# A change to a kernel

A Trainium2 kernel in raw Bass. Each change is traced through the code before it is run; then its result is given, and at the end why.

## The inputs

From the reference program:

~~~python
D_MODEL = 1024
BATCH = 1
SEQ = 256
DEPTH = 1
SB_WIDTH = D_MODEL // 2
SB_HEAD_DIM = 64
SB_HEADS = SB_WIDTH // SB_HEAD_DIM
SB_BLOCK = 128
HGRN_WIDTH = D_MODEL // 2
HGRN_HEAD_DIM = 128
HGRN_HEADS = HGRN_WIDTH // HGRN_HEAD_DIM
HGRN_CHUNK = 64
N_EXPERTS = 32
TOP_K = 4
D_FF = D_MODEL
SWIGLU_ALPHA = 1.702
SWIGLU_LIMIT = 7.0
EXPERT_BLOCK = 128
DEEPNORM_ALPHA = (2 * DEPTH) ** 0.25
DEEPNORM_BETA = (8 * DEPTH) ** -0.25
LN_EPS = 1e-5
RMS_EPS = 1e-6
IN_SPLITS = (SB_WIDTH, SB_WIDTH, SB_WIDTH, HGRN_WIDTH, HGRN_WIDTH, HGRN_WIDTH, HGRN_WIDTH, D_MODEL, D_MODEL)
IN_WIDTH = sum(IN_SPLITS)
GRID_W = 64
HEAD_DIM = 64
NA_HEADS = D_MODEL // 256
NA_WIDTH = NA_HEADS * HEAD_DIM
NA_KR_MAX = 8
NA_KC = 16
MLA_HEADS = D_MODEL // 128
MLA_NOPE = 64
MLA_ROPE = 32
MLA_V = 64
MLA_Q_RANK = 384
MLA_KV_RANK = 256
MLA_WIDTH = MLA_HEADS * MLA_V
ROPE_THETA = 10000.0
Q_BLOCK = 128
CONV_WIDTH = D_MODEL // 4
CONV_K = 3
D_MIX = NA_WIDTH + MLA_WIDTH + CONV_WIDTH
EPS = 1e-6
def setup_inputs(seed=0):
    out = dict(first_inputs(seed))
    for name, value in second_inputs(seed + 1).items():
        if name != "x":
            out[name + "_2"] = value
    return out
def setup_inputs(seed=0):
    import zlib
    import numpy as np
    out = dict(_drawn_inputs(seed))
    spreads = {}
    factors = {'hgrn_lb_logits': 8.0,
     'hgrn_norm_g': 6.514,
     'router_b': 6.779,
     'expert_b_up': 8.0,
     'expert_b_down': 8.0,
     'norm1_g_2': 3.602,
     'norm2_g_2': 3.8,
     'na_q_g_2': 8.0,
     'na_k_g_2': 8.0,
     'na_rpb_2': 8.0,
     'mla_q_a_g_2': 8.0,
     'mla_kv_a_g_2': 4.115,
     'mla_qn_g_2': 8.0,
     'mla_kn_g_2': 8.0,
     'mla_qr_g_2': 8.0,
     'mla_kr_g_2': 8.0,
     'conv_b_2': 64.0,
     'out_norm_g_2': 3.978}
    for name, (base, spread) in spreads.items():
        noise = np.random.default_rng([zlib.crc32(name.encode()), seed]).standard_normal(out[name].shape)
        drawn = base * np.exp(spread * noise) if base else spread * noise
        out[name] = __import__('jax').numpy.asarray(drawn.astype(out[name].dtype))
    for name, factor in factors.items():
        out[name] = (out[name] * factor).astype(out[name].dtype)
    return out
~~~

## The kernel

This version passes the check below. Parts that the changes do not touch are left out, as marked.

~~~python
from contextlib import ExitStack
import numpy as np
import concourse.bass as bass
from concourse import mybir
F32 = mybir.dt.float32
I32 = mybir.dt.int32
U32 = mybir.dt.uint32
R32 = mybir.dt.float32r
ALU = mybir.AluOpType
ACT = mybir.ActivationFunctionType
AX = mybir.AxisListType
P = 128
T = 256
TT = T // P
D = 1024
KD = D // P
CH = 256
SLOTS = 12
EARLY = 6
RING1 = 4
# ... lines 21 to 27 left out
E = 32
# ... lines 29 to 33 left out
PER = 12
# ... lines 35 to 38 left out
NA = 4
# ... lines 40 to 45 left out
ROWS, at = {}, 0
for name, n in (("lb", 8), ("hnorm", 4), ("convw", 6), ("convb", 2), ("onorm", 8), ("n1", 8), ("n2", 8),
                ("bada", 48), ("cqg", 3), ("ckvg", 2), ("naq", 1), ("nak", 1), ("c", 8), ("q96", 1), ("k96", 1)):
    ROWS[name] = at
    at += n
NROWS = at
SHIFT1, SCALE1, GATE1, SHIFT2, SCALE2, GATE2 = range(0, 48, 8)
# ... lines 53 to 55 left out
def act_copy(nc, out, x):
    return nc.scalar.activation(out, x, ACT.Copy)
# ... lines 58 to 61 left out
    def link(ins):
        c[1] += 1
        ins.then_inc(c[0], 1)
        eng.wait_ge(c[0], c[1])
# ... lines 66 to 68 left out
    def link(ins):
        c[0] += 1
        assert c[0] <= per
        ins.then_inc(sem, 1)
        eng.wait_ge(sem, base + c[0])
# ... lines 74 to 105 left out
def first_chunks(a):
# ... lines 107 to 109 left out
    for kind, c in FIRST:
# ... lines 111 to 113 left out
        else:
            w = tiled[{"in": "w_in", "ada": "w_ada_2", "out": "w_out"}[kind]]
            c = IN_ORDER[c] if kind == "in" else c
            out.append((w[:, :, c * CH:(c + 1) * CH], 8, CH))
    return out
def last_chunks(a):
# ... lines 120 to 122 left out
    for c0, n in ((768, CH), (1024, CH), (1280, 160), (0, CH), (256, CH)):
# ... lines 124 to 127 left out
    for c0 in (512, 1440, 1440 + CH, 1440 + 2 * CH):
        out.append((into[:, :, c0:c0 + CH], 8, CH))
    w = a["w_out_2"][0].rearrange("(k p) n -> p k n", p=P)
    for c in range(4):
        out.append((w[:, :, c * CH:(c + 1) * CH], 8, CH))
    w = a["w_gu_2"][0].rearrange("(k p) n -> p k n", p=P)
    for c in range(F2 // CH):
        for half in (0, F2):
            out.append((w[:, :, half + c * CH:half + (c + 1) * CH], 8, CH))
    w = a["w_down_2"][0].rearrange("(j k p) n -> j p k n", p=P, k=2)
    for c in range(KF2 // 2):
        out.append((w[c], 2, 1024))
    return out
COLUMN = {0: 768, 1: 1024, 2: 1280, 3: 0, 4: 256, 8: 512}
# ... lines 142 to 147 stand in the diff
L_CONV = 9
L_OUT = 12
L_GU = 16
L_DOWN = 38
N_LAST = 49
def slot_first(k, i, kt, n):
    kind, c = FIRST[i]
    return k.ring[:, OUT_SLOT + c if kind == "out" else i % RING1, 0:kt * n].rearrange("p (k n) -> p k n", k=kt)
def slot_last(k, i, kt, n):
    return k.ring[:, LATE[i % len(LATE)], 0:kt * n].rearrange("p (k n) -> p k n", k=kt)
def load_first(k, sp, lo, hi):
    for i in range(lo, min(hi, N_FIRST)):
        src, kt, n = k.first[i]
        if i >= RING1:
            kind, c = FIRST[i - RING1]
            if kind == "ada":
                sp.wait_ge(k.ada_step, c // 2 + 1)
            elif kind == "in":
                sp.wait_ge(k.w_low1, 2 * c + 2)
        kind = FIRST[i][0]
        sp.dma_start(slot_first(k, i, kt, n), src).then_inc(k.out_in if kind == "out" else k.first_in[i % RING1], 16)
def first_arrived(k, eng, kind, c):
# ... lines 170 to 172 left out
    else:
        eng.wait_ge(k.first_in[i % RING1], 16 * (i // RING1 + 1))
    _, kt, n = k.first[i]
    return slot_first(k, i, kt, n)
def high_half(nc, k, act, n):
    kind, c, half = SPLITS[n]
    w = first_arrived(k, act, kind, c).rearrange("p k n -> p (k n)")
    if n >= 4:
        act.wait_ge(k.half_used, n - 3)
    act_copy(nc, k.whi1[:, n % 4, :], w[:, half * 1024:(half + 1) * 1024]).then_inc(k.w_high1, 1)
def low_half(nc, k, dve, n):
    kind, c, half = SPLITS[n]
    i = FIRST.index((kind, c))
    _, kt, cols = k.first[i]
    w = slot_first(k, i, kt, cols).rearrange("p k n -> p (k n)")
    dve.wait_ge(k.w_high1, n + 1)
    nc.vector.tensor_tensor(k.wlo1[:, n % 4, :], w[:, half * 1024:(half + 1) * 1024],
                            k.whi1[:, n % 4, :].bitcast(F32), ALU.subtract).then_inc(k.w_low1, 1)
# ... lines 191 to 193 left out
PASSES = ((0, 0), (0, 1), (1, 0))
# ... lines 195 to 201 left out
        last = nc.tensor.matmul(k.ps[g:g + 32, 7, :].rearrange("p (s n) -> p s n", s=2),
                                k.cwin[:, q, 31 - pair:63 - pair], w[:, :, q, :], start=(pair == 0 and q < 4),
                                stop=(pair == N_ADA - 1 and q >= 4), skip_group_check=True)
# ... lines 205 to 208 left out
        last = nc.tensor.matmul(k.ps[:, 6, m * 32:(m + 1) * 32], k.ada_acc[:, m * P:(m + 1) * P], k.pick[:, :],
                                start=True, stop=True)
# ... lines 211 to 233 left out
def transpose_tokens(nc, k, out, x, first, n, wait=None):
    for t in range(TT):
        if wait is not None:
            wait(t)
        for j in range(n):
            last = nc.tensor.transpose(out[:, j * T + t * P:j * T + (t + 1) * P],
                                       x[:, t, (first + j) * P:(first + j + 1) * P], k.ident[:, :])
    return last
# ... lines 242 to 248 left out
def first_mix(nc, k, a):
    sem = k.sem
# ... lines 251 to 255 left out
    o_done, o_copied, on_ready, turned = (sem(n) for n in ("hg_out", "hg_copied", "hg_normed", "hg_turned"))
# ... lines 257 to 269 left out
    with k.ctx_block("first_mix") as blk:
        @blk.sync
        def _(sp):
            for half in range(2):
# ... lines 274 to 280 stand in the diff
            sp.dma_start(k.b_up[:, :], a["expert_b_up"][0]).then_inc(k.bias_in, 16)
            load_first(k, sp, RING1, FIRST.index(("branch", 0)) + RING1)
            for dst, src in k.broadcasts:
                sp.dma_start(dst, src).then_inc(k.bcast_in, 16)
        @blk.gpsimd
        def _(pool):
            link = chain(k, pool, "pool")
            link(nc.gpsimd.memset(k.ident[:, :], 0.0))
            nc.gpsimd.affine_select(out=k.ident[:, :], in_=k.ident[:, :], compare_op=ALU.not_equal, fill=1.0,
# ... lines 290 to 302 left out
            for l, n in enumerate(LEVELS):
# ... lines 304 to 314 left out
        def _(pe):
# ... lines 316 to 332 left out
            def z(g):
# ... lines 334 to 337 left out
                for b in range(2):
# ... lines 339 to 341 left out
                    last = nc.tensor.matmul(k.ps[:, bank, T:T + P], key[:, P:T], q[:, P:T], start=False, stop=False,
                                            skip_group_check=True)
                last.then_inc(z_done, 1)
            def keep_sums(g):
                pe.wait_ge(lk_ready, g + 1)
                for b in range(2):
                    bank, lk = pair[g % 2][b], k.lk[g % 2]
                    nc.tensor.matmul(k.ps[:, bank, 0:T], k.tri[:, :], lk[:, b, 0:T], start=False, stop=False,
                                     skip_group_check=True)
                    nc.tensor.matmul(k.ps[:, bank, P:T], k.ones[:, :], lk[:, b, T:T + P], start=False, stop=False,
                                     skip_group_check=True)
                    last = nc.tensor.matmul(k.ps[:, bank, T:T + P], k.tri[:, :], lk[:, b, T:T + P], start=False, stop=True,
                                            skip_group_check=True)
# ... lines 355 to 377 left out
            def chunk_half(i, half):
# ... lines 379 to 382 left out
                xs = (k.xhi, k.xlo)
# ... lines 384 to 403 left out
            for i in range(N_IN):
                for half in range(2):
# ... lines 406 to 434 left out
                    if at == (20, 1):
                        pe.wait_ge(on_ready, 1)
                        pe.wait_ge(o_evac, 3)
                        transpose_tokens(nc, k, k.flat[:, 1536:2560], k.on, 0, HEADS).then_inc(turned, 1)
# ... lines 439 to 441 left out
        def _(act):
            def evacuate(i):
# ... lines 444 to 449 left out
                elif c in (6, 7):
                    act_copy(nc, k.hq[:, j:j + 2, :], two)
# ... lines 452 to 454 left out
                elif c in (2, 3):
                    ins = act_copy(nc, k.sbk[:, j:j + 2, :], two)
                elif c in (4, 5):
                    ins = act_copy(nc, k.sbv[:, :, (c - 4) * CH:(c - 3) * CH], two)
                elif c in (10, 11):
                    ins = act_copy(nc, k.hgv[:, :, (c - 10) * CH:(c - 9) * CH], two)
                elif c in (12, 13):
                    ins = act_copy(nc, k.hgs[:, j:j + 2, :], two)
                else:
                    g = k.gates[:, 2 * (c - 14):2 * (c - 14) + 2, :]
                    ins = nc.scalar.activation(g, two, ACT.Sigmoid) if i >= 18 else act_copy(nc, g, two)
# ... lines 466 to 469 left out
            def logs(g):
# ... lines 471 to 473 left out
                link(nc.scalar.activation(el, el, ACT.Exp, scale=-1.0))
                nc.scalar.activation(el, el, ACT.Ln, bias=1.0).then_inc(l_ready, 1)
            def exps(g):
                act.wait_ge(arg_ready, g + 1)
                nc.scalar.activation(k.wt[g % 2], k.wt[g % 2], ACT.Exp).then_inc(e_ready, 1)
            def squares(t):
                act.wait_ge(o_done, t + 1)
# ... lines 481 to 493 stand in the diff
                    nc.scalar.activation(k.sgq[:, :, :], k.fbuf[:, :, :], ACT.Ln).then_inc(lb_lf_ready, 1)
                if i in (6, 7, 10, 11):
                    decays({6: 0, 7: 1, 10: 2, 11: 3}[i])
# ... lines 497 to 500 left out
            for i in range(N_IN):
                if i + 1 < N_IN:
                    high_half(nc, k, act, 2 * i + 2)
                    high_half(nc, k, act, 2 * i + 3)
                if i:
                    later(i - 1)
                if i == 1:
                    act.wait_ge(cols_ready, 2)
                    nc.scalar.activation(k.cact[:, :], k.cols[:, ROWS["c"]:ROWS["c"] + KD], ACT.Sigmoid)
                    nc.scalar.activation(lb, k.lb[:, 8:12], ACT.Sigmoid).then_inc(lb_lf_ready, 1)
                if i == 7:
                    act.wait_ge(rows_turned, 2)
                    act_copy(nc, k.bupT[:, :], hg)
# ... lines 514 to 517 left out
                if i == 18:
                    act.wait_ge(sums, 1)
                    nc.scalar.activation(root, ss, ACT.Sqrt, bias=k.eps[:, 1:2], scale=1.0 / P).then_inc(roots, 1)
# ... lines 521 to 523 left out
                if i == N_IN - 1:
                    act.wait_ge(k.ada_step, N_ADA)
                    act_copy(nc, k.ada_acc[:, :], k.ps[:, 7, :]).then_inc(k.ada_copied, 1)
# ... lines 527 to 529 left out
        def _(dve):
# ... lines 531 to 548 left out
            def weights(step):
# ... lines 550 to 557 left out
                link(nc.vector.tensor_tensor(s, k.ident[:, :], hg[:, 448:449].to_broadcast([P, P]), ALU.mult))
                for l, n in enumerate(LEVELS):
# ... lines 560 to 578 left out
            def out(g):
                dve.wait_ge(pv_done, g + 1)
                for b in range(2):
                    r = slice(64 * b, 64 * b + 64)
                    ins = nc.vector.tensor_copy(k.osbT[r, g, :], k.ps[r, pair[g % 2][b], 0:T])
                ins.then_inc(o_evac, 1)
            nc.vector.memset(k.bb[:, :, 0:1], 0.0)
# ... lines 586 to 599 stand in the diff
                if i + 1 < N_IN:
                    low_half(nc, k, dve, 2 * i + 2)
                    low_half(nc, k, dve, 2 * i + 3)
                if i == 1:
                    dve.wait_ge(consts, 2)
                    dve.wait_ge(rows_turned, 1)
                    nc.vector.tensor_copy(k.cols[:, :], k.ps[:, 7, 0:NROWS]).then_inc(cols_ready, 1)
                    dve.wait_ge(cols_ready, 1)
                    nc.vector.tensor_tensor(k.lb[:, 8:12], k.cols[:, 0:4], k.cols[:, 4:8], ALU.subtract).then_inc(cols_ready, 1)
                    nc.vector.tensor_reduce(k.pick[:, :], k.ident[:, :].rearrange("p (g e) -> p e g", e=E), AX.X, ALU.add)
                if i == 2:
                    dve.wait_ge(lb_lf_ready, 1)
                    nc.vector.tensor_tensor(k.cact[:, :], k.cact[:, :], k.cols[:, ROWS["c"]:ROWS["c"] + KD], ALU.mult)
# ... lines 613 to 676 left out
            dve.wait_ge(turned, 1)
# ... lines 678 to 702 left out
def branches(nc, k, a):
    sem = k.sem
# ... lines 705 to 709 left out
    gates, m, hT, xs = k.gates, k.xT, k.hT1, (k.xhi, k.xlo)
    ms = [[v[:, 4:8, :], v[:, 0:4, :]] for v in xs]
    lg, m8, ix, ixf, one_hot, ex = k.lg, k.m8, k.ix, k.ixf, k.one_hot, k.ex
    bank = ((4, 5), (2, 3))
    with k.ctx_block("branches") as blk:
# ... lines 715 to 732 left out
        def _(pe):
# ... lines 734 to 754 left out
            for c in range(2):
                w = first_arrived(k, pe, "branch", c)
                feature_major(nc, k.flat[:, c * 1024:(c + 1) * 1024], w, k.osbT, 4, 4).then_inc(k.first_used, 1)
# ... lines 758 to 806 left out
        def _(act):
# ... lines 808 to 816 left out
            act_copy(nc, xs[0][:, 0:4, :], k.hgT).then_inc(k.x_high, 1)
            for n in range(S_BRANCH, S_OUT):
                high_half(nc, k, act, n)
            for n, row in enumerate((GATE1, GATE2)):
                for m in range(KD):
                    ins = nc.scalar.activation(k.diag[n][:, m * P:(m + 1) * P], k.ident[:, :], ACT.Copy,
                                               scale=k.mod[:, row + m:row + m + 1])
            ins.then_inc(gd, 1)
            high_half(nc, k, act, S_OUT)
            for half in range(2):
                act.wait_ge(merged, half + 1)
                act_copy(nc, ms[0][half], k.xT[:, 4 * half:4 * half + 4, :]).then_inc(k.x_high, 1)
                for n in ((1, 2), (3, 4, 5, 6, 7))[half]:
                    high_half(nc, k, act, S_OUT + n)
            for t in range(TT):
                act.wait_ge(var, t + 1)
                nc.scalar.activation(k.root[:, t:t + 1], k.mv[:, t, 1:2], ACT.Sqrt, bias=k.eps[:, 0:1]).then_inc(root, 1)
# ... lines 834 to 836 left out
            for t in range(TT):
                act.wait_ge(negmax, t + 1)
                nc.scalar.activation(ex[:, t, :], lg[:, t, :], ACT.Exp, bias=k.small[:, t:t + 1]).then_inc(expd, 1)
# ... lines 840 to 873 left out
        def _(dve):
            link = chain(k, dve, "dve")
            def rest(n, lo, x, hi):
                dve.wait_ge(k.x_high, n)
                nc.vector.tensor_tensor(lo, x, hi.bitcast(F32), ALU.subtract).then_inc(k.x_low, 1)
# ... lines 879 to 977 left out
def experts(nc, k, a):
    sem = k.sem
# ... lines 980 to 984 left out
    gT_done, gT_ready, base_done = sem("gate_turned"), sem("gateT_ready"), sem("bias_sum_done")
# ... lines 986 to 988 left out
    up, down, turned, rows, seT = k.ps[:, 0:2, :], k.ps[:, 2, :], k.ps[:, 3:5, :], k.ps[:, 5:7, :], k.ps[:, 7, 0:T]
# ... lines 990 to 992 left out
    def flat(ap):
        return ap.rearrange("p a n -> p (a n)")
    with k.ctx_block("experts") as blk:
        @blk.sync
        def _(sp):
# ... lines 998 to 1001 left out
            def refill(first, done, lo, hi):
                for i in range(lo, hi):
                    sp.wait_ge(used, done + 2 * (i - PLACES + 1))
                    load_expert(k, sp, a, first, i)
            def rounds(done):
                with sp.Fori(0, E // 4 - 1) as g:
                    refill(g * 4, g * (2 * GROUP) + done, PLACES, GROUP + PLACES)
                refill(E - 4, done + (E - 4) * PER, PLACES, GROUP)
            rounds(0)
            with sp.If(extra > 0):
                with sp.Fori(0, extra) as r:
                    refill(0, r * (E * PER) + E * PER, 0, PLACES)
                    rounds(r * (E * PER) + E * PER)
            for dst, src in k.late_loads:
                sp.dma_start(dst, src).then_inc(k.ln_in, 16)
            done = extra * (E * PER)
            for i, slot in enumerate(LATE):
                src, kt, cols = k.last[i]
                q = (slot - EARLY) % SLOTS
                sp.wait_ge(used, done + (E * PER + q + 1 - 2 * PLACES))
                sp.dma_start(slot_last(k, i, kt, cols), src).then_inc(k.last_in[i], 16)
        @blk.tensor
        def _(pe):
            def scatter():
                for t, out in enumerate(scat):
                    for half in range(2):
# ... lines 1028 to 1038 stand in the diff
                for half in range(2):
                    last = nc.tensor.matmul(out[:, half, :], k.gateT[0:E, t * P:(t + 1) * P],
                                            k.b_dn[:, half * 512:(half + 1) * 512], start=True, stop=True)
# ... lines 1042 to 1044 left out
            def pair(group, two, n):
                pe.wait_ge(xg_ready, n + 1)
                for h in range(2):
# ... lines 1048 to 1050 left out
                    for q in range(KD):
# ... lines 1052 to 1054 left out
                        for u in range(2):
                            for a2 in range(2):
                                c = a2 * 1024 + u * 512
                                last = nc.tensor.matmul(up[a2 * CAP:(a2 + 1) * CAP, u, :], k.xg[:, q, h * CAP:(h + 1) * CAP],
                                                        w[:, c:c + 512], start=(q == 0), stop=(q == KD - 1),
                                                        skip_group_check=True)
# ... lines 1061 to 1063 left out
                    for par in range(2):
                        for j in range(4):
                            last = nc.tensor.transpose(turned[:, par, j * P:(j + 1) * P],
                                                       k.hrow[:, hidden_columns(j, par)], k.ident[:, :])
# ... lines 1068 to 1082 left out
                    for j in range(4):
# ... lines 1084 to 1086 left out
                        for kk in range(2):
                            m = 2 * j + kk
                            for a2 in range(2):
                                c = kk * D + a2 * 512
                                last = nc.tensor.matmul(down[a2 * CAP:(a2 + 1) * CAP, :], k.act[:, m % 4, m // 4, :],
                                                        w[:, c:c + 512], start=(m == 0), stop=(m == KF - 1),
                                                        skip_group_check=True)
# ... lines 1094 to 1101 left out
        def _(act):
            act.wait_ge(gT_done, 1)
            act_copy(nc, k.gateT[0:E, :], k.ps[0:E, 7, 0:T]).then_inc(gT_ready, 1)
            act.wait_ge(g_done, 1)
            act_copy(nc, k.xg[:, :, :].rearrange("p k n -> p (k n)"), flat(rows)).then_inc(xg_ready, 1)
            extra = extra_rounds(act)
            nc.scalar.activation(k.trig[:, :, :], k.ang[:, :, :], ACT.Sin).then_inc(k.trig_ready, 1)
            with act.Fori(0, extra + 1) as r, act.Fori(0, pairs) as p:
                n = r * pairs + p
                for h in range(2):
                    act.wait_ge(used, n * 24 + h * 12 + 8)
                    act_copy(nc, k.hrow[:, :], flat(up)).then_inc(hrow_ready, 1)
# ... lines 1114 to 1116 left out
                    if h == 1:
                        act.wait_ge(selps_done, n + 1)
                        act_copy(nc, k.selT[:, :], seT).then_inc(selT_ready, 1)
                        act.wait_ge(g_done, n + 2)
                        act_copy(nc, k.xg[:, :, :].rearrange("p k n -> p (k n)"), flat(rows)).then_inc(xg_ready, 1)
# ... lines 1122 to 1127 left out
        def _(dve):
            def collect(t):
                nc.vector.tensor_tensor(k.acc[:, t, :], k.acc[:, t, :], flat(scat[t]), ALU.add).then_inc(acc_done, 1)
# ... lines 1131 to 1172 left out
def second_mix(nc, k, a):
    sem = k.sem
    x_ready, rms_ready, xn_ready = (sem(n) for n in ("x2_ready", "x2_rms", "xn_ready"))
# ... lines 1176 to 1185 left out
    x2, xn, hT, acc = k.h, k.xn, k.hT2, k.acc
# ... lines 1187 to 1191 left out
    with k.ctx_block("second_mix") as blk:
# ... lines 1193 to 1196 left out
        def _(pe):
# ... lines 1198 to 1216 left out
            for t in range(TT):
                pe.wait_ge(xn_ready, t + 1)
# ... lines 1219 to 1227 left out
            transpose_tokens(nc, k, k.flat[:, 2048:3328], proj[:, :, 768:1408], 0, 5).then_inc(ck_t, 1)
# ... lines 1229 to 1248 left out
            transpose_tokens(nc, k, k.flat[:, 2048:3072], proj[:, :, 0:512], 0, 4).then_inc(na_t, 1)
# ... lines 1250 to 1317 left out
        def _(act):
# ... lines 1319 to 1325 left out
            for b in range(2):
                act.wait_ge(bm_done, 2 * b + 2)
                act_copy(nc, bm[:, b * 1024:(b + 1) * 1024], k.flat[:, b * 1024:(b + 1) * 1024]).then_inc(bm_out, 1)
            for t in range(TT):
                act.wait_ge(x_ready, t + 1)
                link(nc.scalar.activation(xn[:, t, :], x2[:, t, :], ACT.Square, accum_out=k.small[:, 2 + t:3 + t]))
                nc.scalar.activation(k.small[:, 4 + t:5 + t], k.small[:, 2 + t:3 + t], ACT.Sqrt, bias=k.eps[:, 1:2],
                                     scale=1.0 / D).then_inc(rms_ready, 1)
            def square_roots(n, parts):
                act.wait_ge(sums, n + 1)
                for lo, hi, width in parts:
                    ins = nc.scalar.activation(k.sroot[:, lo:hi], ss[:, lo:hi], ACT.Sqrt, bias=k.eps[:, 1:2],
                                               scale=1.0 / width)
                ins.then_inc(roots, 1)
            for t in range(TT):
                act.wait_ge(xnT_done, t + 5)
                for m in range(4, KD):
                    at = 2048 + t * D + m * P
                    ins = nc.scalar.activation(hT[:, m, t * P:(t + 1) * P], k.flat[:, at:at + P], ACT.Identity,
                                               bias=k.mod[:, SHIFT1 + m:SHIFT1 + m + 1], scale=k.ada[:, m:m + 1])
# ... lines 1346 to 1368 left out
            for t in range(TT):
                act_copy(nc, kv[:, t, :], k.flat[:, 2048 + t * D:2048 + (t + 1) * D]).then_inc(q_evac, 1)
            square_roots(3, ((0, 16, 64), (16, 32, 32), (32, 48, 64)))
            def exps(i):
# ... lines 1373 to 1375 left out
                for t in range(TT):
                    src = k.sB[:, i % 2, t, :] if i < NA else k.ps[:, i % 3, t * T:(t + 1) * T]
                    ins = nc.scalar.activation(k.e[:, i % 2, t, :], src, ACT.Exp, bias=k.nmax[:, i, t:t + 1],
                                               scale=1.0 if i < NA else mscale, accum_out=k.den[:, i, t:t + 1])
# ... lines 1380 to 1389 left out
            nc.scalar.activation(k.k96T[0:96, :, :].rearrange("p h t -> p (h t)"), k.flat[0:96, 2048:4096], ACT.Copy,
                                 scale=k.cols[0:96, ROWS["k96"]:ROWS["k96"] + 1]).then_inc(kT_ready, 1)
# ... lines 1392 to 1394 left out
            nc.scalar.activation(k.q96T[0:96, :, :].rearrange("p h t -> p (h t)"), k.flat[0:96, 2048:4096], ACT.Copy,
                                 scale=k.cols[0:96, ROWS["q96"]:ROWS["q96"] + 1]).then_inc(qT_ready, 1)
# ... lines 1397 to 1441 left out
        def _(dve):
# ... lines 1443 to 1458 left out
            for t in range(TT):
                dve.wait_ge(rms_ready, t + 1)
                link(nc.vector.reciprocal(k.small[:, t:t + 1], k.small[:, 4 + t:5 + t]))
                nc.vector.tensor_scalar(xn[:, t, :], x2[:, t, :], k.small[:, t:t + 1], None, ALU.mult).then_inc(xn_ready, 1)
# ... lines 1463 to 1538 left out
            nc.vector.tensor_scalar(k.naT[:, 2:4, :], k.flat[:, 2560:3072].rearrange("p (m t) -> p m t", t=T),
                                    k.cols[:, ROWS["nak"]:ROWS["nak"] + 1], None, ALU.mult).then_inc(naT_ready, 1)
# ... lines 1541 to 1574 left out
            def out(i):
                dve.wait_ge(o_done, i + 1)
                link(nc.vector.reciprocal(k.rden[:, i, :], k.den[:, i, :]))
                nc.vector.tensor_tensor(k.mixed[:, :, i * 64:(i + 1) * 64],
# ... lines 1579 to 1594 left out
def split_matmul(nc, out, stationary, moving, start, stop):
    for n, (i, j) in enumerate(((0, 0), (0, 1), (1, 0))):
        last = nc.tensor.matmul(out, stationary[i], moving[j], start=start and n == 0, stop=stop and n == 2)
    return last
def mix_sums(nc, k, link, lo, hi):
    v, sq = (x[:, :, :].rearrange("p t (g n) -> p t g n", n=64)[:, :, lo:hi] for x in (k.mixed, k.mixsq))
    link(nc.vector.tensor_tensor(sq, v, v, ALU.mult))
    for t in range(TT):
        last = nc.vector.tensor_reduce(k.ss[:, t * 16 + lo:t * 16 + hi], sq[:, t], AX.X, ALU.add)
# ... lines 1604 to 1613 stand in the diff
    x, xn, mixed, hT = k.h, k.xn, k.mixed, k.hraw
    g = mixed[:, :, :].rearrange("p t (g n) -> p (t g) n", n=64)
    with k.ctx_block("output") as blk:
        @blk.sync
        def _(sp):
            load_last(k, sp, L_OUT + len(LATE), N_LAST)
            for half in range(2):
                for t in range(TT):
                    sp.wait_ge(y_ready, half * 2 + t + 1)
                    sp.dma_start(y[0, t * P:(t + 1) * P, half * 512:(half + 1) * 512],
                                 xn[:, t, half * 512:(half + 1) * 512]).then_inc(stored, 16)
            sp.wait_ge(stored, 64)
        @blk.tensor
        def _(pe):
            def chunk(i):
                pe.wait_ge(w_high, i - L_OUT + 1)
# ... lines 1630 to 1663 stand in the diff
                w = chunk(L_DOWN + c)
                pe.wait_ge(m_high, c + 1)
                pe.wait_ge(m_low, c + 1)
                final = c == KF2 // 2 - 1
                groups = [(half, t, kk) for half in range(2) for t in range(TT) for kk in range(2)]
# ... lines 1669 to 1675 stand in the diff
                    if final and kk == 1:
                        last.then_inc(mlp_done, 1)
                if not final:
                    last.then_inc(k.last_used, 1)
        @blk.scalar
        def _(act):
            def high_w(i):
# ... lines 1683 to 1685 left out
                act_copy(nc, k.whi[i % 2][:, :], k.ring[:, LATE[i % len(LATE)], :]).then_inc(w_high, 1)
            def high_m(c):
                act.wait_ge(a_ready, c + 1)
# ... lines 1689 to 1711 stand in the diff
                s = slice(c * CH, (c + 1) * CH)
                for t in range(TT):
                    ins = nc.scalar.activation(xn[:, t, s], x[:, t, s], ACT.Square,
                                               accum_out=k.small[:, 8 + 2 * c + t:9 + 2 * c + t])
                if c < 3:
                    high_w(L_OUT + 2 + c)
            ins.then_inc(x3_sq, 1)
            act.wait_ge(x3_sum, 1)
# ... lines 1720 to 1731 stand in the diff
                nc.scalar.activation(k.sB[:, c % 2, :, :].rearrange("p t n -> p (t n)"), k.gsum[:, c % 2, :],
                                     ACT.Sigmoid).then_inc(sig, 1)
                high_w(L_GU + 2 * c + 3)
# ... lines 1735 to 1740 left out
        def _(dve):
            link = chain(k, dve, "dve")
            def low_w(i):
                dve.wait_ge(w_high, i - L_OUT + 1)
                nc.vector.tensor_tensor(k.wlo[i % 2][:, :], k.ring[:, LATE[i % len(LATE)], :],
                                        k.whi[i % 2][:, :].bitcast(F32), ALU.subtract).then_inc(w_low, 1)
            def low_m(c):
# ... lines 1748 to 1760 stand in the diff
            for t in range(TT):
# ... lines 1762 to 1772 stand in the diff
                s = slice(c * CH, (c + 1) * CH)
                link(nc.vector.tensor_tensor(xn[:, :, s], k.ps[:, 4 + c, :].rearrange("p (t n) -> p t n", t=TT),
                                             bc(k.gB[:, 0, s], 1, TT), ALU.mult))
                nc.vector.tensor_tensor(x[:, :, s], x[:, :, s], xn[:, :, s], ALU.add).then_inc(xs, 1)
# ... lines 1777 to 1780 left out
                .then_inc(x3_sum, 1)
            dve.wait_ge(rroot, 1)
            link(nc.vector.reciprocal(k.small[:, 0:2], k.root[:, :]))
# ... lines 1784 to 1796 stand in the diff
                low_w(L_GU + 2 * c + 2)
                dve.wait_ge(k.last_used, L_GU + 2 * c + 1)
                added(k.gsum[:, c % 2, :], c, 0).then_inc(g_sum, 1)
# ... lines 1800 to 1810 left out
                low_w(L_DOWN + c)
                low_m(c)
            for half in range(2):
# ... lines 1814 to 1820 stand in the diff
        k = Kit()
        k.sem = lambda name: whole.enter_context(nc.semaphore(name))
        k.ctx_block = lambda name: nc.Block(name=name)
        def sb(name, shape, dt=F32):
            return whole.enter_context(nc.sbuf_tensor(name, shape, dt))
        k.ps = whole.enter_context(nc.psum_tensor("ps", [P, 8, 512], F32))
        k.flat = k.ps[:, :, :].rearrange("p b n -> p (b n)")
        k.ring = sb("ring", [P, SLOTS, SLOT])
        k.ident, k.ones, k.strict, k.tri = (sb(n, [P, P]) for n in ("ident", "ones", "strict", "tri"))
# ... lines 1830 to 1832 left out
        k.cols = sb("cols", [P, NROWS])
        k.bupT = sb("bupT", [P, 2 * KF * E])
        k.mod, k.cact = sb("mod", [P, 48]), sb("cact", [P, KD])
        k.small = sb("small", [P, 64])
        k.h = sb("h", [P, TT, D])
        k.x, k.xT = sb("x_gates", [P, TT, D]), sb("xT_bias", [P, KD, T])
        k.gB = k.x
        k.xn = sb("xn", [P, TT, D])
        k.krg, k.qrg = sb("krg", [P, 32]), sb("qrg", [P, 32])
        k.ada, k.flip = sb("ada", [P, 2 * KD]), sb("flip", [P, P])
# ... lines 1843 to 1847 left out
        k.chosen, k.gate = (sb(n, [P, TT, E]) for n in ("chosen", "gate"))
        k.place = sb("place", [P, TT, E + 2])
# ... lines 1850 to 1852 left out
        k.first_in = [k.sem(f"first_in{i}") for i in range(RING1)]
# ... lines 1854 to 1865 left out
        k.evac, k.ln_var, k.ln_root, k.turned, k.hT_ready, k.sums, k.roots = (k.sem(n) for n in (
# ... lines 1867 to 1869 left out
        k.first, k.last = first_chunks(a), last_chunks(a)
# ... lines 1871 to 2005 left out
~~~

## The check

Each version is built for the chip and then run in the instruction-level simulator with its race detector on. The run must end, and the outputs must be finite and agree with the reference within bounds. A version can fail by a data race, a semaphore race, a deadlock, NaN or inf, wrong values, a read of memory that it has not written, or a refusal by the build. The simulator fills memory that was never written with NaN and refuses most reads of bytes that still belong to an earlier tile. The race detector takes semaphore waits and drains, with what follows from them, as order. Queue order serves between TensorE's matmuls and transposes, except in the row-tile case below; on another engine it does not order a compute instruction's write after an earlier compute instruction's read, whatever the distance. It also counts as data races, when nothing orders them, two engines on one PSUM bank and 32-partition quadrant, reads included; two matmuls from different row tiles of one tiling mode into one bank and quadrant; and two Pool instructions in which different Q7 cores both read or both write the same 16 partitions, the cores being counted from each operand's start partition. A wait on an engine's compute instruction covers its earlier compute instructions. Most reads of SBUF or PSUM bytes last written under another tensor's name are refused, padding included.

## Change 1, to the kernel above

~~~diff
--- before.py
+++ after.py
@@ -142,6 +142,7 @@
 BANK = {0: 0, 1: 1, 2: 2, 3: 3, 4: 0, 8: 1, 9: 2, 10: 3, 11: 7}
 EVAC_BEFORE = {4: 1, 8: 2, 9: 3, 10: 4}
 CONV_AT = 8
+BLOCKS = (0, 2, 4, 6, 1, 3, 5, 7)
 L_UQ = 5
 L_UKV = 7
 L_V = 8
@@ -274,7 +275,7 @@
                 s = slice(half * 512, (half + 1) * 512)
                 for t in range(TT):
                     sp.dma_start(k.x[:, t, s], a["x"][0, t * P:(t + 1) * P, s]).then_inc((k.x_in, x_in2)[half], 16)
-            load_first(k, sp, 0, RING1)
+                load_first(k, sp, half, 1 if half == 0 else RING1)
             sp.wait_ge(consts, 2)
             for dst, src in k.row_loads:
                 sp.dma_start(dst, src).then_inc(rows_in, 16)
@@ -481,13 +482,12 @@
                 nc.scalar.activation(k.sq1[:, t, :], hg, ACT.Square)
                 act_copy(nc, k.on[:, t, :], hg).then_inc(o_copied, 1)
             link = chain(k, act, "act")
-            high_half(nc, k, act, 0)
             for half in range(2):
                 act.wait_ge(xT_done, half + 1)
                 s = slice(4 * half, 4 * half + 4)
                 act_copy(nc, k.xhi[:, s, :].rearrange("p k t -> p (k t)"), k.flat[:, half * 1024:(half + 1) * 1024])\
                     .then_inc(x_high, 1)
-            high_half(nc, k, act, 1)
+                high_half(nc, k, act, half)
             def later(i):
                 if i == 4:
                     act.wait_ge(f_ready, 1)
@@ -586,14 +586,13 @@
             nc.vector.memset(k.cwin[:, :, :], 0.0)
             nc.vector.memset(k.eps[:, 0:1], LN_EPS)
             link(nc.vector.memset(k.eps[:, 1:2], RMS_EPS))
-            low_half(nc, k, dve, 0)
             for half in range(2):
                 dve.wait_ge(x_high, half + 1)
                 s = slice(4 * half, 4 * half + 4)
                 nc.vector.tensor_tensor(k.xlo[:, s, :].rearrange("p k t -> p (k t)"), k.flat[:, half * 1024:(half + 1) * 1024],
                                         k.xhi[:, s, :].rearrange("p k t -> p (k t)").bitcast(F32), ALU.subtract)\
                     .then_inc(x_low, 1)
-            low_half(nc, k, dve, 1)
+                low_half(nc, k, dve, half)
             for i in range(N_IN):
                 for step in WEIGHTS_FIRST.get(i, ()):
                     weights(step)
@@ -1028,11 +1027,11 @@
                         last = nc.tensor.matmul(out[:, half, :], k.selT[:, t * P:(t + 1) * P],
                                                 k.y[:, half * 512:(half + 1) * 512], start=True, stop=True)
                     last.then_inc(sc_done, 1)
+            for t in range(TT):
+                last = nc.tensor.transpose(k.ps[0:E, 7, t * P:(t + 1) * P], k.gate[:, t, :], k.ident[:, :])
+            last.then_inc(gT_done, 1)
             pe.wait_ge(hot_ready, 1)
             gather(nc, k).then_inc(g_done, 1)
-            for t in range(TT):
-                last = nc.tensor.transpose(k.ps[0:E, 7, t * P:(t + 1) * P], k.gate[:, t, :], k.ident[:, :])
-            last.then_inc(gT_done, 1)
             pe.wait_ge(gT_ready, 1)
             pe.wait_ge(k.bias_in, 32)
             for t, out in enumerate((up, turned)):
@@ -1604,10 +1603,10 @@
     return last
 def output(nc, k, a, y):
     sem = k.sem
-    mn, mt, mT_ready, xs = (sem(n) for n in ("mix_normed", "mix_turned", "mixT_ready", "x3_added"))
+    mn, mt, xs = (sem(n) for n in ("mix_normed", "mix_turned", "x3_added"))
     rroot, xn_ready, xt = sem("x3_rms"), sem("x3_normed"), sem("x3_turned")
-    w_high, w_low, h_own, h_high, h_low, m_high, m_low = (sem(n) for n in (
-        "w_high", "w_low", "h_own", "h_high", "h_low", "mlp_high", "mlp_low"))
+    w_high, w_low, h_high, h_low, m_high, m_low = (sem(n) for n in (
+        "w_high", "w_low", "h_high", "h_low", "mlp_high", "mlp_low"))
     x3_sq, x3_sum, mlp_done = sem("x3_squares"), sem("x3_sum"), sem("mlp_done")
     g_sum = sem("gate_sum")
     sig, a_ready, stored, y_ready = sem("gate_sigmoid"), sem("mlp_ready"), sem("stored"), sem("y_out")
@@ -1630,34 +1629,43 @@
                 pe.wait_ge(w_low, i - L_OUT + 1)
                 _, kt, n = k.last[i]
                 return [v[:, 0:kt * n].rearrange("p (k n) -> p k n", k=kt) for v in (k.whi[i % 2], k.wlo[i % 2])]
-            transpose_tokens(nc, k, k.flat[:, 0:2048], mixed, 0, KD, lambda t: pe.wait_ge(mn, t + 1)).then_inc(mt, 1)
-            pe.wait_ge(h_high, 2)
-            pe.wait_ge(h_low, 2)
+            def turned(x, ready, done):
+                for t in range(TT):
+                    pe.wait_ge(ready, t + 1)
+                    for m in range(KD):
+                        ins = nc.tensor.transpose(k.flat[:, m * T + t * P:m * T + (t + 1) * P], x[:, t, m * P:(m + 1) * P],
+                                                  k.ident[:, :])
+                        if t == TT - 1 and m % 2:
+                            ins.then_inc(done, 1)
+            turned(mixed, mn, mt)
             for c in range(4):
                 w = chunk(L_OUT + c)
-                for t in range(TT):
-                    for q in range(KD):
-                        last = split_matmul(nc, k.ps[:, 4 + c, t * CH:(t + 1) * CH],
-                                            [v[:, q, t * P:(t + 1) * P] for v in (k.hhi, k.hlo)], [v[:, q, :] for v in w],
-                                            q == 0, q == KD - 1)
+                for i, q in enumerate(BLOCKS):
+                    if c == 0:
+                        pe.wait_ge(h_low, i + 1)
+                    for t in range(TT):
+                        for u, v in PASSES:
+                            last = nc.tensor.matmul(k.ps[:, 4 + c, t * CH:(t + 1) * CH],
+                                                    (k.hhi, k.hlo)[u][:, q, t * P:(t + 1) * P], w[v][:, q, :],
+                                                    start=(i == t == u == v == 0), stop=(i == KD - 1 and t == 1 and u == 1),
+                                                    skip_group_check=True)
                 last.then_inc(k.last_used, 1)
-            transpose_tokens(nc, k, k.flat[:, 0:2048], xn, 0, KD, lambda t: pe.wait_ge(xn_ready, t + 1))\
-                .then_inc(xt, 1)
-            pe.wait_ge(h_high, 4)
-            pe.wait_ge(h_low, 4)
+            turned(xn, xn_ready, xt)
             for c in range(F2 // CH):
                 for half in range(2):
                     w = chunk(L_GU + 2 * c + half)
                     if half == 0 and c >= 2:
                         pe.wait_ge(a_ready, c - 1)
-                    for j in range(2):
-                        out = k.ps[:, 4 * (c % 2) + 2 * half + j, :]
-                        for q in range(KD):
+                    for i, q in enumerate(BLOCKS):
+                        if c == half == 0:
+                            pe.wait_ge(h_low, KD + i + 1)
+                        for j in range(2):
+                            out = k.ps[:, 4 * ((c + 1) % 2) + 2 * half + j, :]
                             s = slice(j * P, (j + 1) * P)
                             nc.tensor.matmul(out, w[0][:, q, s], k.hh[:, q, :, :].rearrange("p v t -> p (v t)"),
-                                             start=(q == 0), stop=False, skip_group_check=True)
+                                             start=(i == 0), stop=False, skip_group_check=True)
                             last = nc.tensor.matmul(out[:, 0:T], w[1][:, q, s], k.hhi[:, q, :], start=False,
-                                                    stop=(q == KD - 1), skip_group_check=True)
+                                                    stop=(i == KD - 1), skip_group_check=True)
                     last.then_inc(k.last_used, 1)
             pe.wait_ge(a_ready, F2 // CH - 1)
             for c in range(KF2 // 2):
@@ -1669,7 +1677,7 @@
                 if not final:
                     groups.sort(key=lambda x: x[2])
                 for half, t, kk in groups:
-                    last = split_matmul(nc, k.ps[:, 4 + 2 * half + t, :],
+                    last = split_matmul(nc, k.ps[:, 2 * half + t, :],
                                         [v[:, c % 2, kk, t * P:(t + 1) * P] for v in (k.mhi, k.mlo)],
                                         [v[:, kk, half * 512:(half + 1) * 512] for v in w],
                                         c == 0 and kk == 0, final and kk == 1)
@@ -1689,23 +1697,18 @@
                 if c >= 2:
                     act.wait_ge(k.last_used, L_DOWN + c - 1)
                 act_copy(nc, k.mhi[:, c % 2], k.mlp[:, 2 * c:2 * c + 2, :]).then_inc(m_high, 1)
-            def high_h(n):
-                for half in range(2):
-                    s = slice(4 * half, 4 * half + 4)
-                    act.wait_ge(mT_ready if half else h_own, n + 1)
-                    act_copy(nc, k.hhi[:, s, :], hT[:, s, :]).then_inc(h_high, 1)
             link = chain(k, act, "act")
             link(nc.scalar.activation(k.root[:, :], k.eps[:, :], ACT.Sqrt))
             act.wait_ge(k.sums, 5)
             nc.scalar.activation(k.sroot[:, 0:32], k.ss[:, 0:32], ACT.Sqrt, bias=k.eps[:, 1:2], scale=1.0 / 64)\
                 .then_inc(k.roots, 1)
             high_w(L_OUT)
-            act.wait_ge(mt, 1)
-            for m in range(4, KD):
-                ins = nc.scalar.activation(hT[:, m, :], k.flat[:, m * T:(m + 1) * T], ACT.Copy,
-                                           scale=k.cols[:, ROWS["onorm"] + m:ROWS["onorm"] + m + 1])
-            ins.then_inc(mT_ready, 1)
-            high_h(0)
+            for i, m in enumerate(BLOCKS):
+                act.wait_ge(mt, m // 2 + 1)
+                if i >= 4:
+                    act.wait_ge(h_low, 0 + i - 3)
+                nc.scalar.activation(k.hhi[:, m, :], k.flat[:, m * T:(m + 1) * T], ACT.Copy,
+                                     scale=k.cols[:, ROWS["onorm"] + m:ROWS["onorm"] + m + 1]).then_inc(h_high, 1)
             high_w(L_OUT + 1)
             for c in range(4):
                 act.wait_ge(xs, c + 1)
@@ -1720,12 +1723,13 @@
             nc.scalar.activation(k.root[:, :], k.small[:, 2:4], ACT.Sqrt, bias=k.eps[:, 1:2], scale=1.0 / D)\
                 .then_inc(rroot, 1)
             high_w(L_GU + 1)
-            act.wait_ge(xt, 1)
-            for m in range(4, KD):
-                ins = nc.scalar.activation(hT[:, m, :], k.flat[:, m * T:(m + 1) * T], ACT.Identity,
-                                           bias=k.mod[:, SHIFT2 + m:SHIFT2 + m + 1], scale=k.ada[:, KD + m:KD + m + 1])
-            ins.then_inc(mT_ready, 1)
-            high_h(1)
+            for i, m in enumerate(BLOCKS):
+                act.wait_ge(xt, m // 2 + 1)
+                if i >= 4:
+                    act.wait_ge(h_low, KD + i - 3)
+                nc.scalar.activation(k.hhi[:, m, :], k.flat[:, m * T:(m + 1) * T], ACT.Identity,
+                                     bias=k.mod[:, SHIFT2 + m:SHIFT2 + m + 1], scale=k.ada[:, KD + m:KD + m + 1])\
+                    .then_inc(h_high, 1)
             for c in range(F2 // CH):
                 high_w(L_GU + 2 * c + 2)
                 act.wait_ge(g_sum, c + 1)
@@ -1748,13 +1752,6 @@
                 dve.wait_ge(m_high, c + 1)
                 nc.vector.tensor_tensor(k.mlo[:, c % 2], k.mlp[:, 2 * c:2 * c + 2, :], k.mhi[:, c % 2].bitcast(F32),
                                         ALU.subtract).then_inc(m_low, 1)
-            def low_h(n, own):
-                own.then_inc(h_own, 1)
-                for half in range(2):
-                    s = slice(4 * half, 4 * half + 4)
-                    dve.wait_ge(h_high, 2 * n + half + 1)
-                    nc.vector.tensor_tensor(k.hlo[:, s, :], hT[:, s, :], k.hhi[:, s, :].bitcast(F32), ALU.subtract)\
-                        .then_inc(h_low, 1)
             mix_sums(nc, k, link, 8, 12).then_inc(k.sums, 1)
             dve.wait_ge(k.roots, 5)
             link(nc.vector.reciprocal(k.srs[:, 0:32], k.sroot[:, 0:32]))
@@ -1762,11 +1759,12 @@
                 v = g[:, t * 16:(t + 1) * 16, :]
                 nc.vector.tensor_tensor(v, v, bc(k.srs[:, t * 16:(t + 1) * 16], 2, 64), ALU.mult).then_inc(mn, 1)
             low_w(L_OUT)
-            dve.wait_ge(mt, 1)
-            for m in range(4):
-                ins = nc.vector.tensor_scalar(hT[:, m, :], k.flat[:, m * T:(m + 1) * T],
-                                              k.cols[:, ROWS["onorm"] + m:ROWS["onorm"] + m + 1], None, ALU.mult)
-            low_h(0, ins)
+            for i, m in enumerate(BLOCKS):
+                dve.wait_ge(h_high, i + 1)
+                nc.vector.scalar_tensor_tensor(out=k.hlo[:, m, :], in0=k.flat[:, m * T:(m + 1) * T],
+                                               scalar=k.cols[:, ROWS["onorm"] + m:ROWS["onorm"] + m + 1],
+                                               in1=k.hhi[:, m, :].bitcast(F32), op0=ALU.mult, op1=ALU.subtract)\
+                    .then_inc(h_low, 1)
             low_w(L_OUT + 1)
             for c in range(4):
                 dve.wait_ge(k.last_used, L_OUT + c + 1)
@@ -1784,13 +1782,14 @@
             for t in range(TT):
                 nc.vector.tensor_scalar(xn[:, t, :], x[:, t, :], k.small[:, t:t + 1], None, ALU.mult).then_inc(xn_ready, 1)
             low_w(L_GU + 1)
-            dve.wait_ge(xt, 1)
-            for m in range(4):
-                ins = nc.vector.tensor_scalar(hT[:, m, :], k.flat[:, m * T:(m + 1) * T], k.ada[:, KD + m:KD + m + 1],
-                                              k.mod[:, SHIFT2 + m:SHIFT2 + m + 1], ALU.mult, ALU.add)
-            low_h(1, ins)
+            for i, m in enumerate(BLOCKS):
+                dve.wait_ge(h_high, KD + i + 1)
+                link(nc.vector.tensor_scalar(hT[:, m, :], k.flat[:, m * T:(m + 1) * T], k.ada[:, KD + m:KD + m + 1],
+                                             k.mod[:, SHIFT2 + m:SHIFT2 + m + 1], ALU.mult, ALU.add))
+                nc.vector.tensor_tensor(k.hlo[:, m, :], hT[:, m, :], k.hhi[:, m, :].bitcast(F32), ALU.subtract)\
+                    .then_inc(h_low, 1)
             def added(out, c, half):
-                v = k.ps[:, 4 * (c % 2) + 2 * half:4 * (c % 2) + 2 * half + 2, :]
+                v = k.ps[:, 4 * ((c + 1) % 2) + 2 * half:4 * ((c + 1) % 2) + 2 * half + 2, :]
                 return nc.vector.tensor_reduce(out.rearrange("p (j t) -> p j t", j=2),
                                                v.rearrange("p j (v t) -> p j t v", v=2), AX.X, ALU.add)
             for c in range(F2 // CH):
@@ -1814,7 +1813,7 @@
                 s = slice(half * 512, (half + 1) * 512)
                 for t in range(TT):
                     dve.wait_ge(mlp_done, 2 * half + t + 1)
-                    link(nc.vector.tensor_tensor(xn[:, t, s], k.ps[:, 4 + 2 * half + t, :], k.gB[:, 1, s], ALU.mult))
+                    link(nc.vector.tensor_tensor(xn[:, t, s], k.ps[:, 2 * half + t, :], k.gB[:, 1, s], ALU.mult))
                     nc.vector.tensor_tensor(xn[:, t, s], xn[:, t, s], x[:, t, s], ALU.add).then_inc(y_ready, 1)
 def program(nc, a, y):
     with ExitStack() as whole:
~~~

### Trace

1. The hunks, in order.
   - Adds the constant `BLOCKS`.
   - `first_mix` sync: `load_first` moves inside the x-half loop.
   - `first_mix` scalar and vector: `high_half`/`low_half` 0 and 1 move inside the x-half loop.
   - `experts` tensor: the gate transposes into bank 7 move ahead of the `hot_ready` wait and the gather.
   - `output`: drops `mT_ready` and `h_own`. `mt`/`xt` count per bank, `h_high`/`h_low` count per block (8 each round).
   - PE: a new `turned`, the out projection with q outermost, gate/up with q outside j and swapped banks, down in banks 0-3.
   - ACT and DVE: `hhi` and `hlo` come from PSUM, `added` uses swapped banks, and the tail reads `2*half+t`.

2. Are the first loads complete? Half 0 calls `load_first(0, 1)` and half 1 calls `load_first(1, 4)`. Chunks 0 to 3 are issued once each, and `load_first(k, sp, RING1, ...)` follows as before. All four have `i < RING1`, so none waits. This closes.

3. Can `first_mix` lock up or lose an order?
   - ACT: wait `xT_done` 1, copy, `high_half` 0 (waits chunk 0's `first_in`, `n < 4` so no `half_used` wait), then the same for 1.
   - DVE: wait `x_high` 1, `xlo`, then `low_half(0)` waits `w_high1 >= 1`; then 2 and 2.
   - The increments come in that order, so there is no cycle. `low_half(0)` now comes later than before and `low_half(1)` still follows both `xlo` halves, so a PE wait on `w_low1` carries at least the old order.

4. Gate transposes: who writes `k.gate`, and was `hot_ready` its only cover? The gate is softmax data. `ex` and the routing names are bound in `branches`, an earlier block, but the writing lines are left out. Within the visible `experts` lines nothing writes `k.gate`. For the banks, the transposes use bank 7 and the gather feeds `rows`, banks 5 and 6, which ACT copies after `g_done`. ACT's copy of `k.ps[0:E, 7, 0:T]` can therefore overlap the gather, in a different bank. `seT` in bank 7 is written later, under `selps_done`. ACT waits `gT_done` then `g_done`, which now matches PE order. Nothing printed breaks here, though the gather body is left out.

5. `turned(mixed, mn, mt)`: block m occupies columns m*256, so the bank is m//2. At t=1 the increments fall at m=1, 3, 5, 7, giving `mt` 1 to 4. ACT for m waits m//2+1: m=0 waits 1, m=6 waits 4, m=7 waits 4. The t=0 transposes precede these increments on PE, so a wait covers them, and PE is then writing only higher banks. Bank sharing with PE is closed.

6. Do ACT and DVE meet in one bank? The bank order is 0,1,2,3,0,1,2,3.
   - DVE at i waits `h_high >= i+1`, so ACT's read of that block is over.
   - ACT at i=4 (m=1, bank 0) waits `h_low >= 1`, DVE's end of i=0. At i=5 (bank 1) it waits 2, and at i=7 (bank 3) it waits 4.
   - While ACT reads i=4, DVE may be on i=1 to 3, banks 1 to 3. DVE at i=4 needs `h_high` 5.
   - Round two adds KD: 9 at i=4, and 12 at i=7. Round one ends at 8, so a stale count cannot satisfy 9.

   There is no collision and no circular wait: ACT i=4 needs only DVE i=0, which needs only ACT i=0.

7. Operands. `scalar_tensor_tensor` has in0 in PSUM, in1 in SBUF and a `[P,1]` pointer scalar. The Trainium skill's PSUM page allows at most one tensor input from PSUM, and pointer scalars do not count, so this is legal. Its SBUF inputs start at partition 0. ACT computes scale times x, and DVE subtracts `hhi` from the same product, so high plus low again gives the value. In round two DVE writes `hT[:, m]` under `link` and then subtracts, so the read is ordered.

8. Does the out projection accumulate correctly with both t in one bank? Bank 4+c: `start` is true only at i=t=u=v=0, writing columns 0:256. The Trainium skill's PSUM page says this clears `has_written` over the bank. The next passes for t=0 add. At t=1, i=0, v=0 the bits of columns 256:512 are clear, so the matmul overwrites, and later ones add. At i=7, t=1, u=1 `stop` is set, which has no effect on data. The operands `(k.hhi, k.hlo)[u]` and `w[v]` with PASSES (0,0),(0,1),(1,0) equal the old split. All eight q are visited.

9. Are `hhi`/`hlo` ready, and safe to overwrite? At c=0 PE waits `h_low >= i+1`. DVE's increment follows its wait on `h_high`, so ACT's `hhi` write is included. By i=7 `h_low` is 8, so banks 0-3 have been read before `turned(xn, ...)` rewrites them. In round two ACT waits on `xt`, incremented after all four projections on PE, which orders its `hhi` write after their reads. DVE's `hlo` write follows through `h_high`. In round one ACT writes `hhi` while later `mixed` transposes still run; an overlap of `hh` with `mixed` in memory would hurt, but those allocations are left out and no printed line shows one.

10. Gate/up: banks are 4*((c+1)%2)+2*half+j.
    - c=0 uses 4-7. DVE's reads of 4+c precede `xn_ready`, which PE waited on.
    - c=1 uses 0-3, after c=0 waited `h_low` 16.
    - c=2 uses 4-7 after `a_ready` 1.
    - c=9 uses 0-3 and c=10 uses 4-7.

    `added` has the same formula. Each j has a bank of its own with start at i=0, so interleaving j is harmless; `out[:, 0:T]` adds afterwards. `last` is the final j=1 matmul.

11. Down: PE waits `a_ready >= 10`, so c=9 in banks 0-3 is finished while DVE may still read c=10 in 4-7. The outputs are 2*half+t = 0..3, and the tail reads the same banks after `mlp_done`. In the final chunk each bank is completed before PE goes to the next, so the reads are in another bank.

12. Weight halves: does a moved wait make a cycle? ACT does `high_w(12)`, its eight blocks, then `high_w(13)`. DVE does `low_w(12)`, its eight, then `low_w(13)`. PE's chunk 12 needs `w_low` 1. In round two both sides finish index 17 before the blocks, and PE's transposes need only `xn_ready`. No cycle appears.

13. Weighing: no fault follows from printed lines. The riskiest new access is ACT reading the second half of a bank that DVE also reads, closed by `act.wait_ge(h_low, KD + i - 3)` and its round-one twin. Doubt remains over the gate transposes ahead of `hot_ready` and over unseen allocations. The forecast is a pass.

Verdict before the run: it passes the check (chance of passing: 80 in 100).

### Result

The version passed the check.

## Why change 1 passed

A near version failed with a data race:

~~~text
PsumBankConflict: PSUM bank conflict (core 0): Activation READ(ps) and the earlier PE WRITE(ps) both use PSUM bank 0, partitions 0-31, and nothing orders them: the earlier instruction is PE instruction #4232 and engine Activation is only synchronized with PE instructions through #4231.
Prior Instruction I-5507 :  PE Matmult out=[dt.float32@ps_set+384:[[4096, 128], [1, 128]]] in=[dt.float32@ident_set:[[128, 128], [1, 128]], dt.float32@xn_set+1152:[[2048, 128], [1, 128]]] start_tensor_calc=True stop_tensor_calc=True is_transpose=True tile_size=(128, 128) tile_position=(0, 0)  update:S[mix_turned]++1
[cut]
~~~

From that version to this one (the hunks that bear on the fault; 4 others are left out):

~~~diff
--- before.py
+++ after.py
@@ -143,4 +143,5 @@
 EVAC_BEFORE = {4: 1, 8: 2, 9: 3, 10: 4}
 CONV_AT = 8
+BLOCKS = (0, 2, 4, 6, 1, 3, 5, 7)
 L_UQ = 5
 L_UKV = 7
@@ -1635,17 +1636,17 @@
                         ins = nc.tensor.transpose(k.flat[:, m * T + t * P:m * T + (t + 1) * P], x[:, t, m * P:(m + 1) * P],
                                                   k.ident[:, :])
-                        if t == TT - 1:
+                        if t == TT - 1 and m % 2:
                             ins.then_inc(done, 1)
             turned(mixed, mn, mt)
             for c in range(4):
                 w = chunk(L_OUT + c)
-                for q in range(KD):
+                for i, q in enumerate(BLOCKS):
                     if c == 0:
-                        pe.wait_ge(h_low, q + 1)
+                        pe.wait_ge(h_low, i + 1)
                     for t in range(TT):
                         for u, v in PASSES:
                             last = nc.tensor.matmul(k.ps[:, 4 + c, t * CH:(t + 1) * CH],
                                                     (k.hhi, k.hlo)[u][:, q, t * P:(t + 1) * P], w[v][:, q, :],
-                                                    start=(q == t == u == v == 0), stop=(q == KD - 1 and t == 1 and u == 1),
+                                                    start=(i == t == u == v == 0), stop=(i == KD - 1 and t == 1 and u == 1),
                                                     skip_group_check=True)
                 last.then_inc(k.last_used, 1)
@@ -1703,6 +1704,8 @@
                 .then_inc(k.roots, 1)
             high_w(L_OUT)
-            for m in range(KD):
-                act.wait_ge(mt, m + 1)
+            for i, m in enumerate(BLOCKS):
+                act.wait_ge(mt, m // 2 + 1)
+                if i >= 4:
+                    act.wait_ge(h_low, 0 + i - 3)
                 nc.scalar.activation(k.hhi[:, m, :], k.flat[:, m * T:(m + 1) * T], ACT.Copy,
                                      scale=k.cols[:, ROWS["onorm"] + m:ROWS["onorm"] + m + 1]).then_inc(h_high, 1)
@@ -1721,6 +1724,8 @@
                 .then_inc(rroot, 1)
             high_w(L_GU + 1)
-            for m in range(KD):
-                act.wait_ge(xt, m + 1)
+            for i, m in enumerate(BLOCKS):
+                act.wait_ge(xt, m // 2 + 1)
+                if i >= 4:
+                    act.wait_ge(h_low, KD + i - 3)
                 nc.scalar.activation(k.hhi[:, m, :], k.flat[:, m * T:(m + 1) * T], ACT.Identity,
                                      bias=k.mod[:, SHIFT2 + m:SHIFT2 + m + 1], scale=k.ada[:, KD + m:KD + m + 1])\
@@ -1755,6 +1760,6 @@
                 nc.vector.tensor_tensor(v, v, bc(k.srs[:, t * 16:(t + 1) * 16], 2, 64), ALU.mult).then_inc(mn, 1)
             low_w(L_OUT)
-            for m in range(KD):
-                dve.wait_ge(h_high, m + 1)
+            for i, m in enumerate(BLOCKS):
+                dve.wait_ge(h_high, i + 1)
                 nc.vector.scalar_tensor_tensor(out=k.hlo[:, m, :], in0=k.flat[:, m * T:(m + 1) * T],
                                                scalar=k.cols[:, ROWS["onorm"] + m:ROWS["onorm"] + m + 1],
~~~

The easiest break is the handover of PSUM banks 0-3 from PE to the readers. Blocks are 256 columns wide, so m and m+1 (m even) share one 512-column bank.

The near version incremented at every m under `if t == TT - 1:`, and ACT waited `act.wait_ge(mt, m + 1)`. Its message shows this. The PE write at `ps_set+384` is block 1, t=1 (256+128), with source `xn_set+1152` (1024+128) and update `mix_turned`. ACT was synchronized only through #4231, one instruction before #4232. That instruction is block 0's t=1 transpose, which carries the first increment, so ACT's read is block 0, released while PE was filling the same bank.

In this version `if t == TT - 1 and m % 2:` increments only after the odd block, and `act.wait_ge(mt, m // 2 + 1)` waits for the whole bank. PE has then moved to a higher bank.

`BLOCKS` visits banks 0,1,2,3,0,1,2,3, and `act.wait_ge(h_low, 0 + i - 3)` with its KD twin keeps ACT out of a bank until DVE has finished its first block there. The near version lacked that guard too; no message shows that conflict.

The rule is the check's: two engines on one bank and quadrant must be ordered, reads included. The Trainium skill's PSUM page states the same hazard for the chip.

The trace in hindsight. Step 5 decided it: it counts `mt` 1 to 4 at m=1, 3, 5, 7 and notes that PE is then in higher banks, which is exactly what the near version lacked. Step 6 closes the ACT and DVE pairing with 1 to 4 and 9 to 12, and these recount correctly. 

Step 3 names chunk 0 although `SPLITS` is left out. Step 4 rests on left-out lines for the writer of `k.gate` and the gather body, and calling it softmax data is a guess. Step 12 rests on unprinted waits in `high_w`.

The pass settles those doubts for the simulator. The message also shows the `mixed` transposes reading `xn_set`; the home of `hh` stays unprinted, but the run found no race there.

To carry over. When a change splits one PSUM handover into smaller pieces, map each piece to its bank and check that a count releases a bank only after the writer has finished everything in it. Then check that two reading engines are also kept apart per bank.
